# A change to a kernel

A Trainium2 kernel in raw Bass. Each change is traced through the code before it is run; then its result is given, and at the end why.

## The inputs

From the reference program:

~~~python
D_MODEL = 2048
BATCH = 1
SEQ = 256
DEPTH = 2
D_MIX = D_MODEL
HEAD_DIM = 128
N_HEADS_A = 8
N_HEADS_B = 8
D_A = N_HEADS_A * HEAD_DIM
D_B = N_HEADS_B * HEAD_DIM
IDX_HEADS = 16
IDX_DIM = 64
TOPK_MAX = 256
Q_BLOCK = 128
RET_CHUNK = 128
N_BUCKETS = 32
MAX_EXACT = 16
MAX_DISTANCE = 128
ROPE_BASE = 10000.0
EPS = 1e-6
IN_SIZES = (D_A, HEAD_DIM, HEAD_DIM, D_A, IDX_HEADS * IDX_DIM, IDX_DIM, IDX_HEADS, D_B, D_B, D_B, D_B)
N_IN = 2 * D_A + 2 * HEAD_DIM + IDX_HEADS * IDX_DIM + IDX_DIM + IDX_HEADS + 4 * D_B
DEPTH_2 = 1
PLE_DIM = 256
D_CONV = D_MODEL // 2
CONV_K = 3
D_REC = D_MODEL // 2
HG_HEAD_DIM = 128
HG_HEADS = D_REC // HG_HEAD_DIM
HG_VDIM = D_REC // HG_HEADS
CHUNK = 64
LB_FLOOR = 1e-30
IN_SPLITS = [D_CONV, D_CONV, D_CONV, D_CONV,
             D_REC, D_REC, D_REC, D_REC,
             D_MODEL, D_MODEL]
IN_COLS = sum(IN_SPLITS)
_drawn_inputs = setup_inputs
def setup_inputs(seed=0):
    out = dict(first_inputs(seed))
    for name, value in second_inputs(seed + 1).items():
        if name != "x":
            out[name + "_2"] = value
    return out
def setup_inputs(seed=0):
    import zlib
    import numpy as np
    out = dict(_drawn_inputs(seed))
    spreads = {}
    factors = {'q_norm_gain': 8.0,
     'k_norm_gain': 8.0,
     'ret_norm_gain': 4.968,
     'norm_mix_g_2': 4.236,
     'hg_norm_g_2': 64.0,
     'ple_norm_g_2': 64.0,
     'final_norm_g_2': 7.743,
     'p_2': 8.0,
     'w_ple_gate_2': 8.0,
     'w_ple_proj_2': 8.0}
    for name, (base, spread) in spreads.items():
        noise = np.random.default_rng([zlib.crc32(name.encode()), seed]).standard_normal(out[name].shape)
        drawn = base * np.exp(spread * noise) if base else spread * noise
        out[name] = __import__('jax').numpy.asarray(drawn.astype(out[name].dtype))
    for name, factor in factors.items():
        out[name] = (out[name] * factor).astype(out[name].dtype)
    return out
~~~

## The kernel

This version passes the check below. Parts that the changes do not touch are left out, as marked.

~~~python
from contextlib import ExitStack, contextmanager
import math
import numpy as np
import concourse.bass as bass
from concourse import mybir
F32 = mybir.dt.float32
F32R = mybir.dt.float32r
I32 = mybir.dt.int32
U8 = mybir.dt.uint8
ALU = mybir.AluOpType
ACT = mybir.ActivationFunctionType
AX = mybir.AxisListType.X
ds = bass.ds
P = 128
D = 2048
S = 256
M = S // P
KT = D // P
DEPTH = 2
HD = 128
NH = 8
# ... lines 22 to 28 left out
CH = 512
# ... lines 30 to 45 left out
C_MASK = C_ID + P
C_INV = C_MASK + 2 * P
C_QG = C_INV + HD // 2
C_KG = C_QG + M * NH
# ... lines 50 to 56 stand in the diff
               ("lb_param_2", 8), ("ret_norm_gain", 16), ("q_norm_gain", 2), ("k_norm_gain", 2)):
    V2[_n] = (_at, _k)
    _at += _k
NV2 = _at
LEVELS = 7
RAW = 4
SPL = 4
def constants():
# ... lines 65 to 72 left out
    for m in range(M):
        t = (m * P + r)[:, None]
        k[:, C_QG + m * NH:C_QG + (m + 1) * NH] = np.exp(lg[None, :] * t)
        k[:, C_KG + m * NH:C_KG + (m + 1) * NH] = np.exp(-lg[None, :] * t) * SCALE
# ... lines 77 to 88 stand in the diff
        self.eng, self.sem, self.n, self.i, self.per, self.base = eng, sem, start, None, 0, 0
    def wait(self, more=1):
        self.n += more
        self.eng.wait_ge(self.sem, self.n + self.base if self.i is None else self.i * self.per + (self.base + self.n))
    def skip(self, n):
        self.n += n
    def rest(self, n):
        self.eng.wait_ge(self.sem, self.n + n)
@contextmanager
def loop(eng, turns, per):
    with eng.Fori(0, turns) as i:
        for s, n in per.items():
            s.i, s.per, s.base, s.n = i, n, s.n, 0
        yield i
        for s, n in per.items():
            assert s.n == n, (s.sem, s.n, n)
            s.i, s.n, s.base = None, s.base + turns * n, 0
def bc(ap, n):
    return ap.unsqueeze(len(ap.shape)).broadcast_to([*ap.shape, n])
def build(nc, x, c, positions, rel_bias, norm_gain, w_mod, b_mod, w_in, q_norm_gain, k_norm_gain, ret_norm_gain,
# ... lines 109 to 111 left out
    with ctx:
        def sb(name, shape, dt=F32):
            return ctx.enter_context(nc.sbuf_tensor(name, shape, dt))
        def sem(name):
            return ctx.enter_context(nc.semaphore(name))
        xres = sb("xres", [P, M, D])
        ht_hi = sb("ht_hi", [P, KT, S], F32R)
        ht_lo = sb("ht_lo", [P, KT, S], F32R)
        proj = sb("proj", [P, M, 8192])
        raw = sb("raw", [P, RAW, 4, CH])
        w_hi = sb("w_hi", [P, SPL, 2, CH], F32R)
# ... lines 123 to 129 stand in the diff
        lbc = sb("lbc", [P, 3 * NH])
        cs = proj[:, 1, N_IN + 384:N_IN + 640].rearrange("p (a m d) -> p a m d", a=2, m=M)
        xn = sb("xn", [P, 2, M, P])
        ktile = proj[:, 0, N_IN:N_IN + S]
        mb = proj[:, 1, N_IN:N_IN + 384]
        st = sb("st", [P, 64])
# ... lines 136 to 140 left out
        eps = kst[:, C_EPS:C_EPS + 1]
        ones = kst[:, C_MASK + P:C_MASK + P + 1]
        ones128 = kst[:, C_MASK + P:C_MASK + 2 * P]
# ... lines 144 to 160 left out
        bias = scr[:, 0:3072].rearrange("p (h k) -> p h k", h=NH)
# ... lines 162 to 174 left out
        wk = scr[:, 0:2048].rearrange("p (n t) -> p n t", t=S)
        wq = scr[:, 2048:4096].rearrange("p (n t) -> p n t", t=S)
        hq = scr[:, 4096:4352]
        hk = scr[:, 4352:4608]
        hs = scr[:, 4608:5120]
        hb = scr[:, 5120:5376]
        hat = scr[:, 5376:5632].rearrange("p (m t) -> p m t", m=M)
        hax = scr[:, 5632:5760]
        hy = scr[:, 5888:6144].rearrange("p (m d) -> p m d", m=M)
# ... lines 184 to 189 stand in the diff
        gates = nc.dram_tensor("gates", (DEPTH * KT, P), F32, kind="Internal").ap()
        s_const = sem("s_const")
        s_x = sem("s_x")
        s_vec = sem("s_vec")
# ... lines 194 to 204 left out
        dve_passed = sem("dve_passed")
        act_link = sem("act_link")
# ... lines 207 to 265 left out
        lbc_ready = sem("lbc_ready")
        hg_in = sem("hg_in")
        hg_turned = sem("hg_turned")
# ... lines 269 to 285 stand in the diff
        cv_u = sem("cv_u")
        cv_c = sem("cv_c")
        cv_y = sem("cv_y")
# ... lines 289 to 306 left out
        def two(j, col, n):
            return (wa2 if j < 2 else wb2)[:, 4 * (j % 2):4 * (j % 2) + 4, ds(col, n)]
        REC, GATES, CONV = 4096, 8192, 0
# ... lines 310 to 312 left out
        def _(sp):
            free = Seen(sp, raw_read)
            sp.dma_start(vcol[0:96, 0:P], b_mod.rearrange("l (k p) -> (l k) p", p=P)).then_inc(s_vec, 16)
            sp.dma_start(vcol[96:128, 0:P], norm_gain.rearrange("l (k p) -> (l k) p", p=P)).then_inc(s_vec, 16)
            for name, ap in (("c", c), ("norm_mix_g_2", norm_mix_g_2), ("hg_norm_g_2", hg_norm_g_2),
                             ("ple_norm_g_2", ple_norm_g_2), ("lb_param_2", lb_param_2),
                             ("ret_norm_gain", ret_norm_gain), ("q_norm_gain", q_norm_gain),
                             ("k_norm_gain", k_norm_gain)):
                o, k = V2[name]
                sp.dma_start(xn[o:o + k, 0, 0, :], ap.rearrange("l (k p) -> (l k) p", p=P)).then_inc(s_vec, 16)
# ... lines 323 to 329 stand in the diff
                    sp.dma_start(raw[:, j, 0:kts, 0:width], src(j, col, width)).then_inc(raw_landed[j], 16)
            for l in range(DEPTH):
                with loop(sp, 12, {free: 8}) as i:
                    pieces(full(wm[l]), i * CH, CH)
                if l == 0:
                    sp.dma_start(xres[:, :, :], x_rows).then_inc(s_x, 16)
            sp.wait_ge(gate_rows, 1)
            sp.dma_start(gates.rearrange("(l k) p -> k l p", l=DEPTH),
                         ttmp[0:KT, 0:DEPTH * P].rearrange("k (l p) -> k l p", l=DEPTH)).then_inc(gate_out, 16)
            sp.wait_ge(gate_out, 16)
# ... lines 340 to 354 left out
            for j in range(RAW):
                free.wait(2)
                sp.dma_start(raw[:, j, 0:2, :], wp2[:, :, j * CH:(j + 1) * CH]).then_inc(raw_landed[j], 16)
            sp.wait_ge(fin_ready, 2)
            sp.dma_start(out_rows, proj[:, :, 0:D]).then_inc(s_out, 16)
            sp.wait_ge(s_out, 16)
        @block.tensor
        def _(pe):
            pe.sem_inc(split_used, SPL)
            pe.sem_inc(turned, 2)
            pe.sem_inc(mod_summed, 2)
            pe.sem_inc(qi_turned, 2)
            pe.sem_inc(qn_turned, 2)
            pe.sem_inc(rqk_turned, 2)
            pe.sem_inc(hg_turned, 1)
            pe.sem_inc(cv_turned, 2)
# ... lines 371 to 378 stand in the diff
                            taken.wait()
# ... lines 380 to 398 stand in the diff
                with loop(pe, n, {t_in: 2, t_lo: 2}):
                    for b in range(2):
                        t_in.wait()
# ... lines 402 to 406 left out
            pe.wait_ge(s_const, 32)
            pe.transpose(tps[:, 0, 0:P], vcol[:, 0:P], ident)
            pe.transpose(tps[:, 0, P:P + NV2], xn[0:NV2, 0, 0, :], ident[0:NV2, 0:NV2]).then_inc(vec_turned, 1)
            m_sum, m_taken = Seen(pe, raw_read, 8), Seen(pe, mod_taken)
            for l in range(DEPTH):
                with loop(pe, 6, {m_sum: 16, m_taken: 2}):
                    for b in range(2):
                        m_sum.wait(8)
                        m_taken.wait()
                        for j in range(4):
                            for e in range(4):
                                mm = pe.matmul(tps[:, b, j:j + 1], macc[:, b, e, j * P:(j + 1) * P], ones,
                                               start=e == 0, stop=e == 3)
                        mm.then_inc(mod_summed, 1)
# ... lines 421 to 500 left out
            for l in range(DEPTH):
# ... lines 502 to 507 left out
                sparse_heads()
                retention()
                rt.rest(2)
# ... lines 511 to 548 stand in the diff
                    for b in range(2):
                        cin.wait()
                        cy.wait()
                        for m in range(M):
                            pe.transpose(tps[:, b, m * P:(m + 1) * P], xn[:, b, m, :], ident)
                            tr = pe.transpose(tps[:, b, S + m * P:S + (m + 1) * P], lgc[:, b, m, :], ident)
                        tr.then_inc(cv_turned, 1)
            lgc = scr[:, 3584:4096].rearrange("p (b m d) -> p b m d", b=2, m=M)
# ... lines 557 to 565 stand in the diff
            t_lo.rest(2)
            pe.wait_ge(cv_lo, 2 + 8)
            gemm(4, chunk_halves(1), 4)
# ... lines 569 to 578 left out
        def _(act):
            act.sem_inc(acc_taken, 2)
            act.sem_inc(mod_taken, 2)
            act.sem_inc(ret_taken, 2)
# ... lines 583 to 588 left out
            slot_free = Seen(act, split_used)
            results = Seen(act, split_used, SPL)
            t_out = Seen(act, turned, 2)
            def link(ins):
# ... lines 593 to 599 stand in the diff
                    evac(g, b)
                def body(t, first):
                    for x in range(nh):
                        j = x // halves % RAW
                        if x % halves == 0:
                            landed[j].wait(16)
                        slot_free.wait()
                        act.activation(w_hi[:, x % SPL, :, 0:width],
                                       raw[:, j, 2 * (x % halves):2 * (x % halves) + 2, 0:width],
                                       ACT.Copy).then_inc(hi_ready, 1)
# ... lines 610 to 618 stand in the diff
                if evac:
                    take(turns * gb - 1, (turns * gb - 1) % 2)
                else:
                    results.skip(turns * nh)
# ... lines 623 to 635 left out
            def row_sums(n_x):
                for m in range(M):
                    act.activation(proj[:, m, 0:D], xres[:, m, :], ACT.Square, accum_out=st[:, m:m + 1])\
                       .then_inc(act_link, 1)
                linked.wait(2)
                act.activation(st[:, 2:4], st[:, 0:2], ACT.Sqrt, bias=eps, scale=1.0 / D).then_inc(root_ready, 1)
# ... lines 642 to 646 left out
            act.activation(cs[:, 0, :, :], ang_n, ACT.Sin, bias=kst[:, C_HPI:C_HPI + 1]).then_inc(rot_done, 1)
            act.wait_ge(lb_stats, 1)
            act.activation(lb_t[:, 1, :], lb_t[:, 0, :], ACT.Exp).then_inc(lb_exp, 1)
# ... lines 650 to 662 left out
            def to_proj(width=CH, col0=0, func=ACT.Copy, base=0):
                def evac(g, b):
# ... lines 665 to 667 left out
            for l in range(DEPTH):
# ... lines 669 to 687 left out
                with loop(act, 4, {qtn: 2, dr: 4}):
                    qtn.wait(2)
                    act.activation(qt, tps[:, 0, :].rearrange("p (b t) -> p b t", b=2), ACT.Copy).then_inc(qit_ready, 1)
                    for b in range(2):
                        for e in range(2):
                            dr.wait()
                            act.activation(sps[:, e, 0:384], sps[:, e, 0:384], ACT.Relu).then_inc(relu_ready, 1)
                with loop(act, 4, {qnt: 2, mx: 2, pbt: 2}):
# ... lines 696 to 699 left out
                    for b in range(2):
                        mx.wait()
                        act.activation(lg[:, b, 0:P], lg[:, b, 0:P], ACT.Exp, bias=st[:, 44 + 2 * b:45 + 2 * b],
                                       accum_out=st[:, 48 + 2 * b:49 + 2 * b])
                        act.activation(lg[:, b, P:384], lg[:, b, P:384], ACT.Exp, bias=st[:, 45 + 2 * b:46 + 2 * b],
                                       accum_out=st[:, 49 + 2 * b:50 + 2 * b]).then_inc(probs_ready, 1)
                    for b in range(2):
                        pbt.wait()
                        act.activation(pt[:, b, :], tps[:, b, 0:384], ACT.Copy).then_inc(pt_ready, 1)
                with loop(act, 4, {rqt_t: 2, rout: 2, rvar: 1}) as i:
# ... lines 710 to 713 left out
                    for b in range(2):
                        rout.wait()
                        for m in range(M):
                            r = act.activation(ro[:, b, m, :], sps[:, b, m * P:(m + 1) * P], ACT.Copy,
                                               scale=kst[:, ds(C_QG + m * NH + 2 * i + b, 1)])
                        r.then_inc(ret_taken, 1)
                    rvar.wait()
                    act.activation(st[:, 0:4], mv[:, :, 1], ACT.Sqrt, bias=eps).then_inc(ret_root, 1)
                turn(NH // 2)
                turn(NH // 2, kt0=NH, scale=v2("ret_norm_gain", l * NH, NH))
                act.dma_start(proj[:, 0, 0:D], gates[l * KT:(l + 1) * KT, :].rearrange("k p -> (k p)")
                              .partition_broadcast(P)).then_inc(gate_bc, 16)
                split(2, 16, 8)
# ... lines 727 to 734 stand in the diff
                    def evac(g, b):
# ... lines 736 to 765 stand in the diff
            act.wait_ge(cv_hi, 1)
            with loop(act, 4, {cvt: 2, cvc: 2}) as i:
                for b in range(2):
                    cvt.wait()
                    act.activation(ut[:, b, 2:258], tps[:, b, 0:S], ACT.Copy).then_inc(cv_u, 1)
                for b in range(2):
                    cvc.wait()
                    act.activation(ht_hi[:, ds(2 * i + b, 1), :].rearrange("p a t -> p (a t)"), ct[:, b, :],
                                   ACT.Copy).then_inc(cv_hi, 1)
# ... lines 775 to 787 left out
            for m in range(M):
                act.activation(proj[:, m, 0:D], xres[:, m, :], ACT.Square, accum_out=st[:, m:m + 1]).then_inc(act_link, 1)
            linked.wait(2)
            act.activation(st[:, 2:4], st[:, 0:2], ACT.Sqrt, bias=eps, scale=1.0 / D).then_inc(root_ready, 1)
        @block.vector
        def _(dve):
            dve.sem_inc(raw_read, 8)
            dve.sem_inc(turn_lo, 2)
            dve.sem_inc(dots_used, 2)
            dve.sem_inc(y_ready, 2)
            dve.sem_inc(logits_ready, 2)
            dve.sem_inc(yb_ready, 2)
            dve.sem_inc(hg_y, 1)
            dve.sem_inc(cv_y, 2)
            dve.sem_inc(cv_lo, 2)
            linked = Seen(dve, dve_link)
            def link(ins):
                ins.then_inc(dve_link, 1)
                linked.wait()
# ... lines 807 to 813 stand in the diff
                    evac(g, b)
                def body(t, first):
                    for x in range(nh):
                        j = x // halves % RAW
                        hi.wait()
                        inc = 2 // halves
                        dve.tensor_tensor(w_lo[:, x % SPL, :, 0:width],
                                          raw[:, j, 2 * (x % halves):2 * (x % halves) + 2, 0:width],
                                          w_hi[:, x % SPL, :, 0:width].bitcast(F32), ALU.subtract).then_inc(raw_read, 1)
# ... lines 823 to 831 stand in the diff
                        body(i + 1, False)
                if evac:
                    take(turns * gb - 1, (turns * gb - 1) % 2)
                else:
                    results.skip(turns * nh)
            owners = {}
            def turn(n, kt0=0, scale=None, bias=None):
                per = {t_hi: 2}
# ... lines 840 to 843 left out
                with loop(dve, n, per) as i:
                    for b in range(2):
# ... lines 846 to 854 left out
                        elif scale is not None:
                            r = dve.scalar_tensor_tensor(o, tps[:, b, 0:S], scale[:, ds(2 * i + b, 1)], h,
                                                         ALU.mult, ALU.subtract)
                        else:
                            r = dve.tensor_tensor(o, tps[:, b, 0:S], h, ALU.subtract)
# ... lines 860 to 866 stand in the diff
                r = dve.tensor_scalar(ang[:, m, :], kst[:, C_INV:C_INV + HD // 2], pcol[:, m:m + 1], None, ALU.mult)
            link(r)
            big = 1.5 * 2 ** 23
            link(dve.tensor_scalar(ang_n, ang, 1.0 / (2 * math.pi), big, ALU.mult, ALU.add))
# ... lines 871 to 888 left out
            with loop(dve, NB, {}) as i:
                dve.tensor_tensor(onehot[:, ds(i, 1), :].rearrange("p a k -> p (a k)"), bucket,
                                  kst[:, ds(C_B + i, 1)].broadcast_to([P, 384]), ALU.is_equal).then_inc(onehot_ready, 1)
            dve.wait_ge(vec_ready, 1)
            lp = v2("lb_param_2", 0, NH)
            dve.tensor_tensor(lb_t[:, 0, :], lp, lp, ALU.subtract).then_inc(lb_stats, 1)
# ... lines 895 to 904 left out
            for l in range(DEPTH):
                per = {m_free: 2, m_prev: 16}
                per.update({s: 32 for s in m_land})
                with loop(dve, 6, per):
                    for b in range(2):
                        m_free.wait()
                        for j in range(RAW):
                            m_land[j].wait(16)
                            for u in range(2):
                                m_prev.wait()
                                for e in (2 * u, 2 * u + 1):
                                    kt = 4 * j + e
# ... lines 917 to 936 left out
            for l in range(DEPTH):
# ... lines 938 to 995 left out
                with loop(dve, 4, {rsr: 2, rtk: 2, rrt: 1, linked: 3}) as i:
# ... lines 997 to 1007 left out
                    dve.sem_inc(dve_passed, 1)
# ... lines 1009 to 1024 left out
                def gated(g, b):
                    xfree.wait()
                    dve.tensor_tensor(proj[:, 1, b * 1024:(b + 1) * 1024].rearrange("p (m n) -> p m n", m=M),
                                      acc[:, b, :, :],
                                      proj[:, 0, ds(g * CH, CH)].unsqueeze(1).broadcast_to([P, M, CH]),
                                      ALU.mult).then_inc(acc_taken, 1)
                owners[gated] = {xfree: 2}
                split(2, 16, 8, evac=gated)
# ... lines 1033 to 1089 stand in the diff
            with loop(dve, 4, {cuu: 2, chh: 2, cll: 2, linked: 6}) as i:
                for b in range(2):
                    cll.wait()
                    cuu.wait()
# ... lines 1094 to 1099 left out
                    dve.tensor_tensor(ct[:, b, :], ct[:, b, :], tps[:, b, S:2 * S], ALU.mult).then_inc(cv_y, 1)
                for b in range(2):
                    chh.wait()
                    at = ds(2 * i + b, 1)
                    dve.tensor_tensor(ht_lo[:, at, :].rearrange("p a t -> p (a t)"), ct[:, b, :],
                                      ht_hi[:, at, :].rearrange("p a t -> p (a t)").bitcast(F32),
                                      ALU.subtract).then_inc(cv_lo, 1)
# ... lines 1107 to 1112 left out
            def add_x(g, b):
                xs = xres[:, :, ds(g * CH, CH)]
                dve.tensor_tensor(xs, acc[:, b, :, :], xs, ALU.add).then_inc(acc_taken, 1)
# ... lines 1116 to 1124 left out
            dve.tensor_tensor(xres[:, :, :], xres[:, :, :], proj[:, :, 0:D], ALU.add).then_inc(x_ready, 1)
# ... lines 1126 to 1132 left out
        def _(pool):
            pool.sem_inc(x_ready, 2)
            linked = Seen(pool, pool_link)
            def link(ins):
                ins.then_inc(pool_link, 1)
                linked.wait()
# ... lines 1139 to 1170 left out
            for l in range(DEPTH):
# ... lines 1172 to 1193 left out
                with loop(pool, 4, {qnf: 2, lbf: 2}) as i:
                    for b in range(2):
                        h = 2 * i + b
                        qnf.wait()
                        pool.tensor_tensor(xn[:, b, :, :], proj[:, :, ds(QA + h * HD, HD)],
                                           rs9[:, :, ds(h, 1)].broadcast_to([P, M, HD]), ALU.mult).then_inc(qn_ready, 1)
                        lbf.wait()
                        pool.tensor_tensor(lb_s[:, b, :], bias[:, ds(h, 1), :].rearrange("p a k -> p (a k)"), mb,
                                           ALU.add).then_inc(lb_ready, 1)
# ... lines 1203 to 1207 left out
                with loop(pool, 4, {rqf: 2, linked: 2, rdone: 2}) as i:
                    for b in range(2):
# ... lines 1210 to 1217 left out
                        pool.tensor_tensor(rqk[:, b, :, :, half:HD], t4[2], t4[3], ALU.add).then_inc(rot_done, 1)
# ... lines 1219 to 1222 left out
                for g in range(4):
                    accs.wait()
                    b = g % 2
                    t = xres[:, :, g * CH:(g + 1) * CH]
                    pool.tensor_tensor(t, t, proj[:, 1, b * 1024:(b + 1) * 1024].rearrange("p (m n) -> p m n", m=M),
# ... lines 1228 to 1243 stand in the diff
            lgc = scr[:, 3584:4096].rearrange("p (b m d) -> p b m d", b=2, m=M)
            with loop(pool, 4, {cvf: 2}) as i:
                for b in range(2):
                    k = 2 * i + b
# ... lines 1248 to 1263 left out
def kernel(**inputs):
# ... lines 1265 to 1268 left out
    consts, levels = constants()
# ... lines 1270 to 1276 left out
~~~

## The check

Each version is built for the chip and then run in the instruction-level simulator with its race detector on. The run must end, and the outputs must be finite and agree with the reference within bounds. A version can fail by a data race, a semaphore race, a deadlock, NaN or inf, wrong values, a read of memory that it has not written, or a refusal by the build. The simulator fills memory that was never written with NaN and refuses most reads of bytes that still belong to an earlier tile. The race detector takes semaphore waits and drains, with what follows from them, as order. Queue order serves between TensorE's matmuls and transposes, except in the row-tile case below; on another engine it does not order a compute instruction's write after an earlier compute instruction's read, whatever the distance. It also counts as data races, when nothing orders them, two engines on one PSUM bank and 32-partition quadrant, reads included; two matmuls from different row tiles of one tiling mode into one bank and quadrant; and two Pool instructions in which different Q7 cores both read or both write the same 16 partitions, the cores being counted from each operand's start partition. A wait on an engine's compute instruction covers its earlier compute instructions. Most reads of SBUF or PSUM bytes last written under another tensor's name are refused, padding included.

## Change 1, to the kernel above

~~~diff
--- before.py
+++ after.py
@@ -50,7 +50,8 @@
 C_B = C_KG + M * NH
 C_EPS = C_B + NB
 C_HPI = C_EPS + 1
-C_N = C_HPI + 1
+C_PW = C_HPI + 1
+C_N = C_PW + 2
 V1 = {"b_mod": (0, 96), "norm_gain": (96, 32)}
 V2, _at = {}, 0
 for _n, _k in (("c", 16), ("norm_mix_g_2", 16), ("hg_norm_g_2", 8), ("ple_norm_g_2", 16), ("conv_w_2", 24),
@@ -77,12 +78,13 @@
     k[:, C_B:C_B + NB] = np.arange(NB)
     k[:, C_EPS] = EPS
     k[:, C_HPI] = math.pi / 2
-    lv = np.zeros((P, LEVELS + 1, P), np.float32)
+    k[:, C_PW:C_PW + 2] = -0.5
+    lv = np.zeros((P, 5, P), np.float32)
     for n in range(LEVELS):
         b = 64 >> n
-        lv[:, n] = ((r[:, None] // (2 * b) == r[None, :] // (2 * b)) & (r[:, None] // b % 2 == 0)
-                    & (r[None, :] // b % 2 == 1))
-    lv[:, LEVELS] = np.eye(P)
+        lv[:, max(n - 3, 0)] += ((r[:, None] // (2 * b) == r[None, :] // (2 * b)) & (r[:, None] // b % 2 == 0)
+                                 & (r[None, :] // b % 2 == 1))
+    lv[:, 4] = np.eye(P)
     return k, lv
 class Seen:
     def __init__(self, eng, sem, start=0):
@@ -123,7 +125,7 @@
         w_lo = sb("w_lo", [P, SPL, 2, CH], F32R)
         scr = sb("scr", [P, 6144])
         kst = sb("kst", [P, C_N])
-        lvm = sb("lvm", [P, LEVELS + 1, P], U8)
+        lvm = sb("lvm", [P, 5, P], U8)
         vcol = sb("vcol", [P, P + NV2])
         modc = sb("modc", [P, DEPTH * 48])
         acol = sb("acol", [P, DEPTH * KT])
@@ -184,6 +186,12 @@
         cg2 = scr[:, 0:2048].rearrange("p (m n) -> p m n", m=M)
         ut = scr[:, 2048:2048 + 2 * 258].rearrange("p (b t) -> p b t", b=2)
         ct = scr[:, 2560 + 8:2560 + 8 + 512].rearrange("p (b t) -> p b t", b=2)
+        def level_views(dst, src):
+            for n in range(LEVELS):
+                h = 64 >> n
+                dv, sv = (a.rearrange("p (n two t) -> p n two t", two=2, t=h) for a in (dst[:, n, :], src))
+                yield (n, (dv[:, :, 0, :], sv[:, :, 0, :]), (dv[:, :, 1, :], sv[:, :, 1, :]),
+                       sv[:, :, 0, h - 1:h].broadcast_to([P, S // (2 * h), h]))
         acc = ctx.enter_context(nc.psum_tensor("acc", [P, 2, M, CH], F32))
         tps = ctx.enter_context(nc.psum_tensor("tps", [P, 2, CH], F32))
         sps = ctx.enter_context(nc.psum_tensor("sps", [P, 2, CH], F32))
@@ -269,17 +277,18 @@
         hg_sig = sem("hg_sig")
         hg_f = sem("hg_f")
         hg_ln = sem("hg_ln")
-        hg_d = sem("hg_d")
         hg_w = sem("hg_w")
-        hg_wq = sem("hg_wq")
-        hg_wk = sem("hg_wk")
+        hg_b = sem("hg_b")
+        hg_d1 = sem("hg_d1")
+        hg_d2 = sem("hg_d2")
+        hg_x1 = sem("hg_x1")
+        hg_x2 = sem("hg_x2")
+        hg_rstd = sem("hg_rstd")
         hg_a = sem("hg_a")
         hg_at = sem("hg_at")
-        hg_ax = sem("hg_ax")
         hg_axr = sem("hg_axr")
         hg_o = sem("hg_o")
         hg_ss = sem("hg_ss")
-        hg_root = sem("hg_root")
         hg_y = sem("hg_y")
         cv_in = sem("cv_in")
         cv_turned = sem("cv_turned")
@@ -323,7 +332,7 @@
             o, k = V2["conv_w_2"]
             sp.dma_start(xn[o:o + k, 0, 0, :], conv_w_2[0].rearrange("t (k p) -> (t k) p", p=P)).then_inc(s_vec, 16)
             sp.dma_start(kst[:, :], consts).then_inc(s_const, 16)
-            sp.dma_start(scr[:, 3072:4096], levels.rearrange("p n t -> p (n t)")).then_inc(s_const, 16)
+            sp.dma_start(scr[:, 3072:3712], levels.rearrange("p n t -> p (n t)")).then_inc(s_const, 16)
             def pieces(src, col, n, width=CH, kts=4):
                 for j in range(RAW):
                     free.wait(2)
@@ -371,8 +380,8 @@
             lo = Seen(pe, raw_read, 8 + 8 * 12 * DEPTH)
             taken = Seen(pe, acc_taken)
             t_in, t_lo = Seen(pe, turn_in), Seen(pe, turn_lo)
-            def gemm(turns, halves, group, width=CH):
-                def body():
+            def gemm(turns, halves, group, width=CH, side=None, side_per=None):
+                def body(t, first):
                     for x, (slot, kts) in enumerate(halves):
                         buf = x // group % 2
                         if x % group == 0:
@@ -380,19 +389,26 @@
                         lo.wait()
                         for u, kt in enumerate(kts):
                             for m in range(M):
-                                hi_m, lo_m = (t[:, kt, m * P:(m + 1) * P] for t in (ht_hi, ht_lo))
-                                first, last = x % group == 0 and u == 0, x % group == group - 1 and u == len(kts) - 1
+                                hi_m, lo_m = (a[:, kt, m * P:(m + 1) * P] for a in (ht_hi, ht_lo))
+                                start, stop = x % group == 0 and u == 0, x % group == group - 1 and u == len(kts) - 1
                                 o = acc[:, buf, m, 0:width]
-                                pe.matmul(o, hi_m, w_hi[:, slot, u, 0:width], start=first, stop=False)
+                                pe.matmul(o, hi_m, w_hi[:, slot, u, 0:width], start=start, stop=False)
                                 pe.matmul(o, hi_m, w_lo[:, slot, u, 0:width], start=False, stop=False)
-                                mm = pe.matmul(o, lo_m, w_hi[:, slot, u, 0:width], start=False, stop=last)
+                                mm = pe.matmul(o, lo_m, w_hi[:, slot, u, 0:width], start=False, stop=stop)
                         mm.then_inc(split_used, 1)
+                        if side:
+                            side(t, x, first)
                 taken.rest(2)
-                if turns == 1:
-                    body()
+                per = {taken: len(halves) // group, lo: len(halves)}
+                if side:
+                    body(0, True)
+                    with loop(pe, turns - 1, {**per, **side_per}) as i:
+                        body(i + 1, False)
+                elif turns == 1:
+                    body(0, True)
                 else:
-                    with loop(pe, turns, {taken: len(halves) // group, lo: len(halves)}):
-                        body()
+                    with loop(pe, turns, per) as i:
+                        body(i, False)
             def chunk_halves(n):
                 return [(h % SPL, (2 * h, 2 * h + 1)) for h in range(8)] * n
             def turn(n):
@@ -511,38 +527,44 @@
                 turn(KT // 2)
                 t_lo.rest(2)
                 gemm(2, chunk_halves(2), 8)
-            hin, hsig, hwq, hwk, hat_r, haxr, hyr = (Seen(pe, s) for s in (
-                hg_in, hg_sig, hg_wq, hg_wk, hg_at, hg_axr, hg_y))
-            def hgrn():
-                with loop(pe, NH, {hin: 1, hsig: 1, hwq: 1, hwk: 1, hat_r: 2, haxr: 1, hyr: 1}) as i:
+            hin, hx1, hx2, hat_r, haxr, hyr = (Seen(pe, s) for s in (hg_in, hg_x1, hg_x2, hg_at, hg_axr, hg_y))
+            def hgrn_out(g):
+                haxr.wait()
+                hat_r.wait()
+                v = [proj[:, m, ds(2048 + g * HD, HD)] for m in range(M)]
+                pe.matmul(tps[:, 1, S:S + P], hat[:, 0, :], v[0], start=True, stop=True)
+                pe.matmul(tps[:, 1, S + P:2 * S], hat[:, 1, :], v[1], start=True, stop=False)
+                pe.matmul(tps[:, 1, S + P:2 * S], hax, v[0], start=False, stop=True).then_inc(hg_o, 1)
+            def hgrn(t, x, first):
+                g, n = 2 * t + x // 8, x % 8
+                begin = first and x < 8
+                if n == 0:
                     hin.wait()
                     for b in range(2):
                         for m in range(M):
                             tr = pe.transpose(tps[:, 0, b * S + m * P:b * S + (m + 1) * P], xn[:, b, m, :], ident)
                     tr.then_inc(hg_turned, 1)
-                    hsig.wait()
-                    hwq.wait()
-                    hwk.wait()
-                    for r in range(2):
-                        if r == 1:
-                            hat_r.wait()
-                        for n in range(4 * r, 4 * r + 4):
-                            for m in range(M):
-                                rows = slice(m * P, (m + 1) * P)
-                                kk = wk[:, n, rows] if n < LEVELS else hk[:, rows]
-                                qq = wq[:, n, rows] if n < LEVELS else hq[:, rows]
-                                mm = pe.matmul(sps[:, n % 4 // 2, (n % 2 * 2 + m) * P:(n % 2 * 2 + m + 1) * P], kk, qq,
-                                               start=True, stop=True)
-                        mm.then_inc(hg_a, 1)
-                    pe.matmul(tps[:, 0, 0:P], wk[:, LEVELS, 0:P], wq[:, LEVELS, P:S], start=True,
-                              stop=True).then_inc(hg_ax, 1)
-                    haxr.wait()
-                    hat_r.wait()
+                if n == 3 and not begin:
+                    hgrn_out(g - 1)
+                if n == 7:
+                    hx1.wait()
+                    hx2.wait()
                     hyr.wait()
-                    v = [proj[:, m, ds(2048 + i * HD, HD)] for m in range(M)]
-                    pe.matmul(tps[:, 1, 0:P], hat[:, 0, :], v[0], start=True, stop=True)
-                    pe.matmul(tps[:, 1, P:S], hat[:, 1, :], v[1], start=True, stop=False)
-                    pe.matmul(tps[:, 1, P:S], hax, v[0], start=False, stop=True).then_inc(hg_o, 1)
+                    for m in range(M):
+                        c0 = m * P
+                        def score(lv, s0, t0, h, o):
+                            return pe.matmul(o, wk[:, lv, c0 + s0:c0 + s0 + h], wk[:, lv, c0 + t0:c0 + t0 + h],
+                                             start=True, stop=True)
+                        region = [sps[:, r // 2, (r % 2 * 2 + m) * P:(r % 2 * 2 + m + 1) * P] for r in range(4)]
+                        for r in range(4):
+                            score(3 + r, 0, 0, P, region[r])
+                        for lv in range(3):
+                            h = 64 >> lv
+                            for s0 in range(0, P, 2 * h):
+                                score(lv, s0, s0 + h, h, region[0][s0:s0 + h, s0 + h:s0 + 2 * h])
+                        pe.matmul(tps[:, 1, c0:c0 + P], hk[:, c0:c0 + P], hq[:, c0:c0 + P], start=True, stop=True)
+                    pe.matmul(tps[:, 0, 0:P], wk[:, LEVELS, 0:P], wk[:, LEVELS, P:S], start=True,
+                              stop=True).then_inc(hg_a, 1)
             cin, cy = Seen(pe, cv_in), Seen(pe, cv_y)
             def conv():
                 with loop(pe, 4, {cin: 2, cy: 2}):
@@ -557,9 +579,12 @@
             turn(KT // 2)
             t_lo.rest(2)
             for col, n in W2_PARTS:
-                gemm(n // 2, chunk_halves(2), 8)
                 if col == GATES:
-                    hgrn()
+                    gemm(n // 2, chunk_halves(2), 8, side=hgrn,
+                         side_per={s: 2 for s in (hin, hx1, hx2, hat_r, haxr, hyr)})
+                    hgrn_out(NH - 1)
+                else:
+                    gemm(n // 2, chunk_halves(2), 8)
             conv()
             cy.rest(2)
             turn(NH // 2)
@@ -593,7 +618,7 @@
                 ins.then_inc(act_link, 1)
                 linked.wait()
             linked = Seen(act, act_link)
-            def split(turns, nh, group, width=CH, halves=2, evac=None):
+            def split(turns, nh, group, width=CH, halves=2, evac=None, side=None, side_per=None):
                 gb = nh // group
                 def take(g, b):
                     results.wait(group)
@@ -610,9 +635,11 @@
                         if evac and x % group == min(3, group - 1) and not (first and x < group):
                             g = x // group - 1
                             take(t * gb + g, g % 2)
+                        if side:
+                            side(t, x, first)
                 body(0, True)
                 if turns > 1:
-                    per = {slot_free: nh, results: nh if evac else 0}
+                    per = {slot_free: nh, results: nh if evac else 0, **(side_per or {})}
                     per.update({s: 16 * nh // (RAW * halves) for s in landed})
                     with loop(act, turns - 1, per) as i:
                         body(i + 1, False)
@@ -727,8 +754,35 @@
             xr.wait(4)
             row_sums(2)
             turn(KT // 2, scale=v2("norm_mix_g_2", 0, KT))
-            hgt, hgf, hgd, hga, hgo = (Seen(act, s) for s in (hg_turned, hg_f, hg_d, hg_ax, hg_o))
+            hgt, hgf, hgd1, hgd2, hga, hgo = (Seen(act, s) for s in (hg_turned, hg_f, hg_d1, hg_d2, hg_a, hg_o))
             hgt.skip(1)
+            def hgrn_cross():
+                hga.wait()
+                act.activation(hax, tps[:, 0, 0:P], ACT.Copy).then_inc(hg_axr, 1)
+            def hgrn_squares():
+                hgo.wait()
+                for m in range(M):
+                    act.activation(hy[:, m, :], tps[:, 1, S + m * P:S + (m + 1) * P], ACT.Square,
+                                   scale=HD ** -0.5, accum_out=st[:, m:m + 1]).then_inc(hg_ss, 1)
+            def hgrn(t, x, first):
+                n = x % 8
+                begin = first and x < 8
+                if n == 0 and not begin:
+                    hgrn_cross()
+                if n == 2:
+                    hgt.wait()
+                    act.activation(hs[:, 0:S], tps[:, 0, S:2 * S], ACT.Sigmoid)
+                    act.activation(hk, tps[:, 0, S:2 * S], ACT.Sigmoid, scale=-1.0)
+                    act.activation(hq, tps[:, 0, 0:S], ACT.Copy).then_inc(hg_sig, 1)
+                if n == 3:
+                    hgf.wait()
+                    act.activation(hs, hs, ACT.Ln).then_inc(hg_ln, 1)
+                if n == 5:
+                    hgd1.wait()
+                    hgd2.wait()
+                    act.activation(wk, wk, ACT.Exp).then_inc(hg_w, 1)
+                if n == 6 and not begin:
+                    hgrn_squares()
             ngroups = 2 + DEPTH * (NCH + 1 + 4)
             for col, n in W2_PARTS:
                 if col == CONV:
@@ -736,30 +790,17 @@
                         act.activation(cg2[:, :, ds(g * CH, CH)], acc[:, b, :, :], ACT.Copy).then_inc(acc_taken, 1)
                 else:
                     evac = to_proj(func=ACT.Sigmoid if col == GATES else ACT.Copy, base=4096 if col == GATES else 0)
-                split(n // 2, 16, 8, evac=evac)
+                if col == GATES:
+                    split(n // 2, 16, 8, evac=evac, side=hgrn, side_per={s: 2 for s in (hgt, hgf, hgd1, hgd2, hga, hgo)})
+                    hgrn_cross()
+                    hgrn_squares()
+                else:
+                    split(n // 2, 16, 8, evac=evac)
                 ngroups += n
                 if col == REC:
                     act.wait_ge(acc_taken, ngroups)
                     act.activation(proj[:, :, 0:1024], proj[:, :, 0:1024], ACT.Silu).then_inc(ga_ready, 1)
                     act.activation(proj[:, :, 3072:4096], proj[:, :, 3072:4096], ACT.Silu).then_inc(ga_ready, 1)
-                if col == GATES:
-                    with loop(act, NH, {hgt: 1, hgf: 1, hgd: 1, hga: 1, hgo: 1, linked: 2}):
-                        hgt.wait()
-                        act.activation(hs[:, 0:S], tps[:, 0, S:2 * S], ACT.Sigmoid)
-                        act.activation(hk, tps[:, 0, S:2 * S], ACT.Sigmoid, scale=-1.0)
-                        act.activation(hq, tps[:, 0, 0:S], ACT.Copy).then_inc(hg_sig, 1)
-                        hgf.wait()
-                        act.activation(hs, hs, ACT.Ln).then_inc(hg_ln, 1)
-                        hgd.wait()
-                        act.activation(wk, wk, ACT.Exp).then_inc(hg_w, 1)
-                        hga.wait()
-                        act.activation(hax, tps[:, 0, 0:P], ACT.Copy).then_inc(hg_axr, 1)
-                        hgo.wait()
-                        for m in range(M):
-                            act.activation(hy[:, m, :], tps[:, 1, m * P:(m + 1) * P], ACT.Square,
-                                           accum_out=st[:, m:m + 1]).then_inc(act_link, 1)
-                        linked.wait(2)
-                        act.activation(st[:, 2:4], st[:, 0:2], ACT.Sqrt, bias=eps, scale=1.0 / HD).then_inc(hg_root, 1)
             act.wait_ge(acc_taken, ngroups)
             act.activation(proj[:, :, 2048:3072], proj[:, :, 2048:3072], ACT.Silu).then_inc(ga_ready, 1)
             cvt, cvc = Seen(act, cv_turned, 2), Seen(act, cv_y, 2)
@@ -807,7 +848,7 @@
             hi = Seen(dve, hi_ready)
             results = Seen(dve, split_used, SPL)
             t_hi, t_lo = Seen(dve, turn_hi), Seen(dve, turn_lo)
-            def split(turns, nh, group, width=CH, halves=2, evac=None):
+            def split(turns, nh, group, width=CH, halves=2, evac=None, side=None, side_per=None):
                 gb = nh // group
                 def take(g, b):
                     results.wait(group)
@@ -823,9 +864,11 @@
                         if evac and x % group == min(3, group - 1) and not (first and x < group):
                             g = x // group - 1
                             take(t * gb + g, g % 2)
+                        if side:
+                            side(t, x, first)
                 body(0, True)
                 if turns > 1:
-                    per = {hi: nh, results: nh if evac else 0}
+                    per = {hi: nh, results: nh if evac else 0, **(side_per or {})}
                     if evac in owners:
                         per.update(owners[evac])
                     with loop(dve, turns - 1, per) as i:
@@ -860,7 +903,7 @@
                         r.then_inc(turn_lo, 1)
             dve.wait_ge(s_pos, 48)
             dve.wait_ge(s_const, 32)
-            dve.tensor_copy(lvm[:, :, :], scr[:, 3072:4096].rearrange("p (n t) -> p n t", t=P))
+            dve.tensor_copy(lvm[:, :, :], scr[:, 3072:3712].rearrange("p (n t) -> p n t", t=P))
             dve.tensor_copy(prow, prow_i)
             link(dve.tensor_copy(pcol, pcol_i))
             for m in range(M):
@@ -1033,57 +1076,67 @@
                 accs.skip(4)
             row_scale()
             turn(KT // 2, scale=v2("norm_mix_g_2", 0, KT))
-            hatd = Seen(dve, hg_at)
-            hsg, hln, hwr, har, hrt = (Seen(dve, s) for s in (hg_sig, hg_ln, hg_w, hg_a, hg_root))
+            hsg, hln, hwr, har, hrt = (Seen(dve, s) for s in (hg_sig, hg_ln, hg_w, hg_a, hg_rstd))
+            bsc = hb.rearrange("p (m t) -> p m t", m=M)
+            lfs = hs[:, 0:S].rearrange("p (m t) -> p m t", m=M)
+            def hgrn_merge():
+                har.wait()
+                for r in range(5):
+                    dve.sem_inc(dve_passed, 1)
+                    src = (sps[:, r // 2, r % 2 * S:(r % 2 + 1) * S] if r < 4 else tps[:, 1, 0:S])\
+                        .rearrange("p (m t) -> p m t", m=M)
+                    o = dve.copy_predicated(hat, lvm[:, r, :].unsqueeze(1).broadcast_to([P, M, P]), src)
+                    if r < 4:
+                        link(o)
+                o.then_inc(hg_at, 1)
+            def hgrn_y(g):
+                hrt.wait()
+                for m in range(M):
+                    og = proj[:, m, ds(3072 + g * HD, HD)]
+                    r = dve.scalar_tensor_tensor(og, tps[:, 1, S + m * P:S + (m + 1) * P], st[:, 4 + m:5 + m], og,
+                                                 ALU.mult, ALU.mult)
+                r.then_inc(hg_y, 1)
+            def hgrn(t, x, first):
+                g, n = 2 * t + x // 8, x % 8
+                begin = first and x < 8
+                if n == 1 and not begin:
+                    hgrn_merge()
+                if n == 2:
+                    hsg.wait()
+                    one_lb, floor = lbc[:, ds(g, 1)], lbc[:, ds(NH + g, 1)]
+                    dve.tensor_scalar(hk, hk, one_lb, None, ALU.mult)
+                    link(dve.tensor_scalar(hb, hs[:, 0:S], one_lb, floor, ALU.mult, ALU.add))
+                    dve.tensor_scalar(hs[:, 0:S], hb, 2.0 ** -60, None, ALU.max)
+                    dve.tensor_scalar(hs[:, S:2 * S], hb, 2.0 ** -60, 2.0 ** 60, ALU.min, ALU.mult).then_inc(hg_f, 1)
+                if n == 4:
+                    hln.wait()
+                    link(dve.tensor_tensor(hs[:, 0:S], hs[:, 0:S], hs[:, S:2 * S], ALU.add))
+                    for m in range(M):
+                        r = dve.tensor_tensor_scan(bsc[:, m, :], ones128, lfs[:, m, :], 0.0, ALU.mult, ALU.add)
+                    r.then_inc(hg_b, 1)
+                    hbd.wait()
+                    for _, first_half, second, mid in level_views(wk, hb):
+                        dve.tensor_tensor(second[0], second[1], mid, ALU.subtract)
+                    dve.tensor_copy(wk[:, LEVELS, P:S], hb[:, P:S]).then_inc(hg_d2, 1)
+                if n == 6:
+                    hwr.wait()
+                    for _, first_half, second, mid in level_views(wk, hq):
+                        dve.tensor_tensor(second[0], second[0], second[1], ALU.mult)
+                    dve.tensor_tensor(wk[:, LEVELS, P:S], wk[:, LEVELS, P:S], hq[:, P:S], ALU.mult).then_inc(hg_x2, 1)
+                if n == 7 and not begin:
+                    hgrn_y(g - 1)
+            hbd = Seen(dve, hg_b)
             for col, n in W2_PARTS:
-                split(n // 2, 16, 8)
                 accs.skip(n)
                 if col == GATES:
                     gar.wait(2)
                     link(dve.memset(hat, 0.0))
-                    bsc = hb.rearrange("p (m t) -> p m t", m=M)
-                    lfs = hs[:, 0:S].rearrange("p (m t) -> p m t", m=M)
-                    with loop(dve, NH, {hsg: 1, hln: 1, hwr: 1, har: 2, hrt: 1, hatd: 2, linked: 10}) as i:
-                        hsg.wait()
-                        one_lb, floor = lbc[:, ds(i, 1)], lbc[:, ds(NH + i, 1)]
-                        dve.tensor_scalar(hk, hk, one_lb, None, ALU.mult)
-                        link(dve.tensor_scalar(hb, hs[:, 0:S], one_lb, floor, ALU.mult, ALU.add))
-                        dve.tensor_scalar(hs[:, 0:S], hb, 2.0 ** -60, None, ALU.max)
-                        dve.tensor_scalar(hs[:, S:2 * S], hb, 2.0 ** -60, 2.0 ** 60, ALU.min, ALU.mult).then_inc(hg_f, 1)
-                        hln.wait()
-                        link(dve.tensor_tensor(hs[:, 0:S], hs[:, 0:S], hs[:, S:2 * S], ALU.add))
-                        for m in range(M):
-                            r = dve.tensor_tensor_scan(bsc[:, m, :], ones128, lfs[:, m, :], 0.0, ALU.mult, ALU.add)
-                        link(r)
-                        for n in range(LEVELS):
-                            h = 64 >> n
-                            bv = hb.rearrange("p (n two t) -> p n two t", two=2, t=h)
-                            dv = wk[:, n, :].rearrange("p (n two t) -> p n two t", two=2, t=h)
-                            mid = bv[:, :, 0, h - 1:h].broadcast_to([P, S // (2 * h), h])
-                            dve.tensor_tensor(dv[:, :, 0, :], mid, bv[:, :, 0, :], ALU.subtract)
-                            dve.tensor_tensor(dv[:, :, 1, :], bv[:, :, 1, :], mid, ALU.subtract)
-                        dve.tensor_tensor(wk[:, LEVELS, 0:P], hb[:, P - 1:P].broadcast_to([P, P]), hb[:, 0:P], ALU.subtract)
-                        dve.tensor_copy(wk[:, LEVELS, P:S], hb[:, P:S]).then_inc(hg_d, 1)
-                        hwr.wait()
-                        dve.tensor_tensor(wq, wk, hq.unsqueeze(1).broadcast_to([P, LEVELS + 1, S]), ALU.mult)\
-                           .then_inc(hg_wq, 1)
-                        for r2 in range(2):
-                            har.wait()
-                            for n in range(4 * r2, 4 * r2 + 4):
-                                src = sps[:, n % 4 // 2, (n % 2) * S:(n % 2 + 1) * S].rearrange("p (m t) -> p m t", m=M)
-                                dve.sem_inc(dve_passed, 1)
-                                r = dve.copy_predicated(hat, lvm[:, n, :].unsqueeze(1).broadcast_to([P, M, P]), src)
-                                if n % 4 < 3:
-                                    link(r)
-                            r.then_inc(hg_at, 1)
-                            hatd.wait()
-                        hrt.wait()
-                        link(dve.reciprocal(st[:, 4:6], st[:, 2:4]))
-                        for m in range(M):
-                            g = proj[:, m, ds(3072 + i * HD, HD)]
-                            r = dve.scalar_tensor_tensor(g, tps[:, 1, m * P:(m + 1) * P], st[:, 4 + m:5 + m], g,
-                                                         ALU.mult, ALU.mult)
-                        r.then_inc(hg_y, 1)
+                    split(n // 2, 16, 8, side=hgrn,
+                          side_per={hsg: 2, hln: 2, hwr: 2, har: 2, hrt: 2, hbd: 2, linked: 12})
+                    hgrn_merge()
+                    hgrn_y(NH - 1)
+                else:
+                    split(n // 2, 16, 8)
             dve.memset(ut, 0.0).then_inc(cv_hi, 1)
             cuu, chh, cll = Seen(dve, cv_u), Seen(dve, cv_hi, 1), Seen(dve, cv_lo)
             cw = v2("conv_w_2", 0, 24)
@@ -1228,16 +1281,32 @@
                                        ALU.add).then_inc(x_ready, 1)
             rstd.wait()
             turn(KT // 2, x_tile)
-            hin = Seen(pool, hg_turned)
-            hwq = Seen(pool, hg_wq)
+            hin, hbr, hwr, hss = (Seen(pool, s) for s in (hg_turned, hg_b, hg_w, hg_ss))
             accs.skip(16)
             pool.wait_ge(ga_ready, 2 * DEPTH + 2)
-            with loop(pool, NH, {hin: 1, hwq: 1}) as i:
+            def hgrn_scale():
+                hss.wait(2)
+                link(pool.tensor_tensor(st[:, 2:4], st[:, 0:2], eps.broadcast_to([P, M]), ALU.add))
+                pool.tensor_tensor(st[:, 4:6], st[:, 2:4], kst[:, C_PW:C_PW + 2], ALU.pow).then_inc(hg_rstd, 1)
+            def hgrn(g, first):
                 hin.wait()
-                pool.tensor_copy(xn[:, 0, :, :], proj[:, :, ds(i * HD, HD)])
-                pool.tensor_copy(xn[:, 1, :, :], proj[:, :, ds(1024 + i * HD, HD)]).then_inc(hg_in, 1)
-                hwq.wait()
-                pool.tensor_tensor(wk, wk, hk.unsqueeze(1).broadcast_to([P, LEVELS + 1, S]), ALU.mult).then_inc(hg_wk, 1)
+                pool.tensor_copy(xn[:, 0, :, :], proj[:, :, ds(g * HD, HD)])
+                pool.tensor_copy(xn[:, 1, :, :], proj[:, :, ds(1024 + g * HD, HD)]).then_inc(hg_in, 1)
+                hbr.wait()
+                for _, first_half, second, mid in level_views(wk, hb):
+                    pool.tensor_tensor(first_half[0], mid, first_half[1], ALU.subtract)
+                pool.tensor_tensor(wk[:, LEVELS, 0:P], hb[:, P - 1:P].broadcast_to([P, P]), hb[:, 0:P],
+                                   ALU.subtract).then_inc(hg_d1, 1)
+                hwr.wait()
+                for _, first_half, second, mid in level_views(wk, hk):
+                    pool.tensor_tensor(first_half[0], first_half[0], first_half[1], ALU.mult)
+                pool.tensor_tensor(wk[:, LEVELS, 0:P], wk[:, LEVELS, 0:P], hk[:, 0:P], ALU.mult).then_inc(hg_x1, 1)
+                if not first:
+                    hgrn_scale()
+            hgrn(0, True)
+            with loop(pool, NH - 1, {hin: 1, hbr: 1, hwr: 1, hss: 2, linked: 1}) as i:
+                hgrn(i + 1, False)
+            hgrn_scale()
             accs.skip(8)
             pool.wait_ge(ga_ready, 2 * DEPTH + 3)
             cvf = Seen(pool, cv_turned)
~~~

### Trace

1. Hunks in order.
- Constants: `C_PW` adds two columns of -0.5. `lv` shrinks to 5 masks: levels 0–3 summed in mask 0, levels 4–6 in masks 1–3, the identity in mask 4.
- `lvm` becomes [P, 5, P]; `level_views` is new.
- Semaphores: hg_d, hg_wq, hg_wk, hg_ax and hg_root go; hg_b, hg_d1, hg_d2, hg_x1, hg_x2 and hg_rstd come.
- The levels DMA and `tensor_copy` shrink to 640 columns.
- PE: `gemm` gains `side`; `hgrn` runs inside it, with scores in sps, tps[:,1,0:S] and tps[:,0,0:P], and outputs in tps[:,1,S:2S].
- ACT, DVE: `split` gains `side`; Sqrt and reciprocal go.
- Pool: builds the first halves of wk, and rstd by `pow`.

2. Masks. For n=0..3, `max(n - 3, 0)` is 0; n=4,5,6 give 1,2,3. Level pairs are disjoint, so the sum stays 0 or 1. 640 = 5·128 matches `scr[:, 3072:3712]`. kst comes from `consts`, whose width follows C_N.

3. Score regions, with levels 0–3 sharing mask 0. `score(3 + r, 0, 0, P, region[r])` puts levels 3..6 in regions 0..3. Then level 0 overwrites region[0][0:64, 64:128], level 1 the blocks [0:32, 32:64] and [64:96, 96:128], and level 2 the blocks with h=16: s0 = 0, 32, 64, 96, outputs at partitions s0..s0+16. Level 2's outputs start at 0, 32, 64, 96, which are legal column tiles; level 1's start at 0 and 64, level 0's at 0. Level 3 pairs (h=8) lie inside 16-blocks and survive. K is 128 for each, so the row tile is always 0: no conflict between row tiles.

4. `has_written`: every score matmul uses start=True and overwrites; nothing accumulates in these banks except region S+P:2S of tps bank 1. There, `hat[:,1]@v[1]` has start=True and `hax@v[0]` start=False right after, with nothing between. Closed.

5. Operands. In wk[:, lv], first halves are exp(mid-b)·k and second halves exp(b-mid)·q. A full matmul of wk with itself gives rows s (first half) × columns t (second half) right under the mask; other products are discarded. Is there overflow among the discarded ones? They are products of bounded exp terms: b decreases and mid-b at a first half is ≤0; b-mid at a second half is ≤0. Both exponents are nonpositive, so the values stay finite. wk[:, LEVELS, 0:P] holds k·exp(b127-b), and P:S holds q·exp(b). With b scanned separately per m from 0.0, that is the right cross term, as in the old code.

6. Which wk words does each engine write? `a.rearrange(... t=h)` over S=256 gives S/(2h) pairs, split between Pool (first halves) and DVE (second halves): disjoint bytes. For level 7, 0:P is Pool's and P:S is DVE's. ACT waits on hgd1 and hgd2 before Exp over the whole wk. Complete.

7. Pool operand hazards. `pool.tensor_tensor(first_half[0], first_half[0], first_half[1])` reads and writes the same partitions, each core its own 16, always from start partition 0. Successive Pool writes to xn, wk and st also use the same core partition maps. The Pool write of wk for g+1 needs PE's score reads of g over: `hbr` is after DVE's hg_b of g+1, which follows in DVE order `hgrn_merge` of g (n==1), which waits `har` (hg_a, after PE's last score). It is ordered: hg_a → DVE's merge wait → hg_b → Pool. DVE's own hg_d2 writes to wk likewise follow that wait.

8. DVE on hb and hs. At n==2, `hb` of g+1 is written; Pool's earlier readers of hb (hg_d1 of g) are covered through ACT's hgd1 wait, hg_w, and DVE's `hwr.wait()`. DVE's own reads of hb at n==4 precede hg_d2, and ACT waits that before hg_w; DVE waits hg_w. ACT writes hs at n==2 of g+1: DVE's scan reads of hs precede hg_b; hg_d2 is a later DVE instruction, and ACT waited hgd2, which covers earlier ones. ACT writes hk and hq at n==2 of g+1: Pool's read of hk precedes hg_x1, DVE's of hq precedes hg_x2, PE's of hk and hq precede hg_a. ACT's `hgrn_cross` at n==0 waits hga, and PE waited hx1 and hx2 before that. Closed.

9. DVE same-engine order. At n==2: `dve.tensor_scalar(hk...)`, then `link(hb)`, then two reads of hb into hs halves, hg_f. hs[:,0:S] is written after `hb` read it; the link covers that. At n==4: hln, link of the add, scan, hg_b, then `hbd.wait()` on the same engine covers the scan before level_views reads hb. hg_b is waited by Pool and DVE. At n==6, in-place multiplies follow hg_w. DVE's links per head: merge r<4 gives 4, n==2 gives 1, n==4 gives 1: 6, and two heads give 12. That matches `linked: 12`. The first body: head 0 has 2 links, head 1 has 6, all before the loop, and base carries them.

10. In `hgrn_merge`, hat is written by copy_predicated over several steps; hat was last read by PE in `hgrn_out` of the prior head. That emits hg_o; ACT waits hgo, squares, hg_ss; Pool waits hss, hg_rstd; DVE waits hrt in hgrn_y(g-1) at n==7, before the next merge at n==1. Ordered. The mask-only writes leave hat's zeros outside the union. After the last link chain, hg_at follows merge 4, which is earlier-covering.

11. PSUM collisions, bank tps0 (tps[:,0]). Transposes of head g at n==0 write tps[:,0,0:512]. ACT's `hgrn_cross` of g-1 reads tps[:,0,0:P]: does PE wait for it before the transposes? PE at n==0 waits only hin (hg_in). Pool's hgrn(g) sets hg_in after `hin.wait()` on hg_turned, and after hgrn_scale of g-2 in program order. Neither follows hg_axr of g-1. PE waits `haxr` only in hgrn_out(g-1) at n==3, after the transposes.

12. Does another wait cover it? PE runs the side after half x's matmuls, which waited `lo` (raw_read by DVE) for half x, and DVE waited `hi_ready` for that half from ACT.ACT issues `act.activation(w_hi...)` for half 8 first and `hgrn_cross()` only after it, because `side(t, x, first)` stands at the end of the turn. So hi_ready for half 8 fires before the cross copy. `lo` starts at 8 + 8·12·DEPTH and steps by one per half, so it gives no slack: PE's wait for half 8 reaches ACT's half-8 split and nothing later.

13. Remaining paths to PE at x=8, head 1. `taken` for that group needs an evacuation of an earlier group, before the cross. hg_in(1) needs hg_turned ≥ 2 (transposes of head 0, over the initial 1), plus Pool's program position after hg_x1(0), which needs hg_w(0) from ACT at n==5. `hgrn_scale` is skipped for the first head; in a middle trip it waits hg_ss of g-2, from ACT at n==6 of g-1. All precede the cross of g-1. DVE's `har` merge at n==1 follows its half-8 subtract and does not touch ACT's copy. `slot_free` makes ACT wait for PE, not the reverse.

14. Trip by hand: at x=7 PE writes tps[:,0,0:P] and raises hg_a to 1. ACT may then read those 128 columns. PE, after half 8's twelve matmuls, transposes head 1 into tps[:,0,0:512], same bank, all quadrants. The removed loop had `haxr.wait()` before the next turn's transposes; the new order has it at n==3. Twelve matmuls usually let the copy finish, but that is time, not order. The pair ACT read / PE write is unordered for heads 1 to 7. The Trainium skill's PSUM page says two engines on one bank and quadrant must be semaphore-guarded.

15. Other places. Bank 1: scores at n==7 wait hyr (initial 1, then y of g-1), which follows the squares and the merge; hgrn_out(g-1) waits hat_r for the merge's reads. sps scores wait hyr too, after the merge. Could the waits cycle? y(g-1) at n==7 on DVE needs Pool's rstd, which needs hg_ss (ACT n==6) and hg_x1(g); PE's n==7 then follows. No cycle. Counts: each PE Seen in `side_per` advances 2 per turn, hss takes 2 per head, Pool's link 1. The last head's cross, squares, merge, y and out stand after the loops.

16. `pow` on Pool with two SBUF inputs and SBUF output: the Trainium skill does not say which ALU ops Pool takes, so it carries a small build risk. rstd is (sum/128 + eps)^-0.5, since Square has scale HD**-0.5; the value is right.

17. Weighing: the masks, counts and values hold. The fault met first is the unordered reuse of tps bank 0 between ACT's cross copy and the next head's transposes, present on every schedule as a missing order. The forecast is a data race.

Verdict before the run: it fails with a data race (chance of passing: 9 in 100).

### Result

The version failed with a data race.

~~~text
PsumBankConflict: PSUM bank conflict (core 0): Activation READ(tps) and the earlier PE WRITE(tps) both use PSUM bank 4, partitions 0-31, and nothing orders them: the earlier instruction is PE instruction #5513 and engine Activation is only synchronized with PE instructions through #5497.
Prior Instruction I-2864 :  PE Matmult out=[dt.float32@tps_set+384:[[1024, 128], [1, 128]]] in=[dt.float32@kst_set:[[516, 128], [1, 128]], dt.float32@xn_set+384:[[512, 128], [1, 128]]] start_tensor_calc=True stop_tensor_calc=True is_transpose=True tile_size=(128, 128) tile_position=(0, 0)  update:S[hg_turned]++1
Current Instruction I-6011 : ACT Activation wait:S[hg_a]>=1 out=[dt.float32@scr_set+5632:[[6144, 128], [1, 128]]] in=[dt.float32@tps_set:[[1024, 128], [1, 128]], 0, 1, 0] func=ActivationFunctionType.Copy  update:S[hg_axr]++1
~~~

## Trying a fix

Steps 11 to 14 found it. PE #5513 is head 1's last transpose; the 16 instructions after #5497 are half 8's twelve matmuls and four transposes. I-6011 is `hgrn_cross`, ordered only by `hg_a>=1`. The `haxr` wait must stand before each next head's transposes, and before the last output.

~~~diff
--- before.py
+++ after.py
@@ -530,5 +530,4 @@
             hin, hx1, hx2, hat_r, haxr, hyr = (Seen(pe, s) for s in (hg_in, hg_x1, hg_x2, hg_at, hg_axr, hg_y))
             def hgrn_out(g):
-                haxr.wait()
                 hat_r.wait()
                 v = [proj[:, m, ds(2048 + g * HD, HD)] for m in range(M)]
@@ -540,4 +539,6 @@
                 begin = first and x < 8
                 if n == 0:
+                    if not begin:
+                        haxr.wait()
                     hin.wait()
                     for b in range(2):
@@ -583,4 +584,5 @@
                     gemm(n // 2, chunk_halves(2), 8, side=hgrn,
                          side_per={s: 2 for s in (hin, hx1, hx2, hat_r, haxr, hyr)})
+                    haxr.wait()
                     hgrn_out(NH - 1)
                 else:
~~~

PE now waits for the previous head's `hg_axr` before transposing, so ACT's read of bank 4 comes first; `hgrn_out` keeps that order for `hax`. The count stays one in the first body, two per loop turn and one at the end. No cycle arises, since `hgrn_cross` needs only its half's split and an earlier `hg_a`. What remains is code never reached so far: Pool's `pow` and the values. Chance of passing: 82 in 100.

The patched version passed the check.

The run confirms the cure under the simulator's race detector: with the `haxr` wait ahead of the transposes the whole program passes, values included; the patched version was not run on a chip. The rest of the change stays. The printed code shows no other place to mend: the scores and `hgrn_out` keep their `hyr` and `hat_r` waits.

## Why change 1 failed

The deciding rule is that two engines on one PSUM bank and quadrant need order, reads included; it stands in the check's rules and in the Trainium skill's PSUM page. Before the change, `haxr.wait()` protected bank 4: it came ahead of the output matmuls, and so of the next turn's transposes. A run on a chip could go wrong (not tried): a collision raises an error and spoils data, and the transposes could replace the columns before the copy.

The trace in hindsight. Steps 11 to 14 decided it, and they hold: in the failing version no path orders the cross copy before the next head's transposes, since `haxr` is waited for only at `n == 3`. Step 2's "whose width follows C_N" rested on a left-out line; the message shows only `kst` itself, 516 wide, and the passing run bears out the load of `consts` into it. Step 14's "usually let the copy finish" was a guess about timing; the message names the write of head 1's last transpose as the earlier access. Step 16's doubt about `pow` is settled for the check: the failing version was built and reached the simulator, and the patched version passed with that line unchanged.

To carry over. When a loop is spread over another loop's turns, check for each PSUM bank and quadrant that some chain of waits still orders one engine's accesses, reads included, before another engine's next access, rather than only before the use of the copied data.
